# A change to a kernel

A Trainium2 kernel in raw Bass. Each change is traced through the code before it is run; then its result is given, and at the end why.

## The inputs

From the reference program:

~~~python
D_MODEL = 1024
BATCH = 1
SEQ = 256
DEPTH = 2
D_MIX = D_MODEL
HEAD_DIM = 64
A_HEADS = 6
A_DIM = A_HEADS * HEAD_DIM
IDX_HEADS = 4
IDX_DIM = 64
TOPK_MAX = 256
Q_BLOCK = 128
B_HEADS = 6
B_DK = 64
B_DV = 64
B_DIM = B_HEADS * B_DV
HGRN_CHUNK = 64
C_GROUPS = 4
C_DIM = D_MIX - A_DIM - B_DIM
C_GROUP_DIM = C_DIM // C_GROUPS
C_CHUNK = 128
ROPE_THETA = 10000.0
F_DENSE = 2816
N_EXPERTS = 8
TOP_K = 2
F_EXPERT = 3584
N_DENSE = (DEPTH + 1) // 2
N_MOE = DEPTH // 2
EPS = 1e-6
IN_WIDTHS = (A_DIM, HEAD_DIM, HEAD_DIM, IDX_HEADS * IDX_DIM, IDX_DIM, IDX_HEADS, B_HEADS * B_DK, B_HEADS * B_DK, B_HEADS * B_DV, B_HEADS * B_DV, 2 * C_DIM)
IN_DIM = sum(IN_WIDTHS)
NSA_HEADS = 6
NSA_KV_GROUPS = 2
NSA_REP = NSA_HEADS // NSA_KV_GROUPS
N_BRANCH = 3
CMP_LEN = 32
CMP_STRIDE = 16
CMP_HIDDEN = 2 * HEAD_DIM
SEL_BLOCK = 64
SEL_TOP_N = 16
WINDOW = 512
NSA_Q_BLOCK = 32
MLA_HEADS = 5
MLA_Q_RANK = 256
MLA_KV_RANK = 128
MLA_NOPE_DIM = 64
MLA_ROPE_DIM = 32
MLA_V_DIM = 64
def setup_inputs(seed=0):
    out = dict(first_inputs(seed))
    for name, value in second_inputs(seed + 1).items():
        if name != "x":
            out[name + "_2"] = value
    return out
def setup_inputs(seed=0):
    import zlib
    import numpy as np
    out = dict(_drawn_inputs(seed))
    spreads = {}
    factors = {'hgrn_out_norm': 5.238,
     'gmlp_vnorm_g': 7.005,
     'gmlp_vnorm_b': 5.12,
     'gmlp_b_s': 7.888,
     'ln1_gain_2': 2.981,
     'cmp_pos_k_2': 8.0,
     'cmp_pos_v_2': 11.847,
     'mla_q_norm_2': 8.0,
     'mla_kv_norm_2': 8.0,
     'ret_gn_gain_2': 6.437,
     'ln2_gain_2': 4.414}
    for name, (base, spread) in spreads.items():
        noise = np.random.default_rng([zlib.crc32(name.encode()), seed]).standard_normal(out[name].shape)
        drawn = base * np.exp(spread * noise) if base else spread * noise
        out[name] = __import__('jax').numpy.asarray(drawn.astype(out[name].dtype))
    for name, factor in factors.items():
        out[name] = (out[name] * factor).astype(out[name].dtype)
    return out
~~~

## The kernel

This version passes the check below. Parts that the changes do not touch are left out, as marked.

~~~python
from contextlib import ExitStack
import numpy as np
import concourse.bass as bass
from concourse import mybir
F32 = mybir.dt.float32
I32 = mybir.dt.int32
ALU = mybir.AluOpType
ACT = mybir.ActivationFunctionType
AX = mybir.AxisListType.X
P = 128
S = 256
D = 1024
KD = D // P
DEPTH = 2
HD = 64
EPS = 1e-6
NEG = -1e30
TAKEN = -3e38
TOPK = 64
F_DENSE, F_EXPERT, D_FF, NE = 2816, 3584, 4096, 8
SLOTS, SLOT = 7, 4096
C = 16
NB = S // C
NCMP = 15
CONST = {}
def constants():
# ... lines 27 to 54 left out
    def rates(theta, dim, heads, at, width=P):
# ... lines 56 to 65 left out
    end = (np.arange(NCMP) * 16 + 31)[None, None, :]
# ... lines 67 to 87 left out
def vector_rows():
    at = [0, 0, 0]
    for tile, name, rows in ((0, "c", 8), (0, "g_norm_mix", 16), (0, "g_norm_ffn", 16), (0, "g_final", 8),
                             (0, "ln1_gain_2", 16), (0, "ln2_gain_2", 16), (0, "final_gain_2", 8),
                             (0, "mla_q_norm_2", 4), (0, "mla_kv_norm_2", 2), (0, "hgrn_lb_logits", 6),
                             (1, "b_ada", 96), (2, "cmp_pos_k_2", 32), (2, "cmp_pos_v_2", 32)):
# ... lines 94 to 96 left out
    for name, rows in (("onorm", 2), ("ret_gain", 6)):
        VEC[name] = (0, at[0])
        at[0] += rows
    assert max(at) <= P
# ... lines 101 to 107 stand in the diff
    return range(3 * g, min(3 * g + 3, len(DENSE_ADA)))
def ffn_groups(width):
    return [(f, min(512, width - f)) for f in range(0, width, 512)]
def stream_items():
    before = [("ada", 0, i) for i in range(4)]
    experts, after = [], []
# ... lines 114 to 151 left out
PLACE = {item: n for n, item in enumerate(BEFORE)}
# ... lines 153 to 157 left out
    def up(self, engine, *name):
        self.last[engine] = self.last.get(engine, 0) + 1
        if name:
            assert (engine, *name) not in self.names, name
            self.names[(engine, *name)] = self.last[engine]
        return 1
    def at(self, engine, *name):
        if self.known is None:
            return 1
        return self.known[(engine, *name)]
    def now(self, engine):
        return self.last[engine]
def program(nc, given, out, known, stop=None, dumps=None):
    count = Counts(known)
    up, at, now = count.up, count.at, count.now
    with ExitStack() as ctx:
# ... lines 174 to 183 left out
        mixT = sb("mixT", [P, KD, S])
# ... lines 185 to 188 left out
        stat = sb("stat", [P, 128])
        table = sb("table", [P, 4, 2, S])
        SCR = sb("scratch", [P, 13200])
        acc = ctx.enter_context(nc.psum_tensor("acc", [P, 4, 512], F32))
        wrk = ctx.enter_context(nc.psum_tensor("wrk", [P, 4, 512], F32))
        def K(name):
            o, n = CONST[name]
            return const[:, o:o + n]
# ... lines 197 to 205 left out
        def column(name, i):
            t, r = VEC[name]
            return vec[:, t, r + i:r + i + 1]
# ... lines 209 to 215 left out
        pe_done, act_done = sem("pe_done"), sem("act_done")
        dve_done, pool_done = sem("dve_done"), sem("pool_done")
# ... lines 218 to 233 left out
        free, counts = {}, {"pe": 0, "dve": 0, "up": 0}
# ... lines 235 to 243 left out
                counts["up"] += ffn_groups(width)[item[-1]][1] // P
# ... lines 245 to 248 left out
        for n, item in enumerate(BEFORE):
            note(n, item)
        before_experts = dict(counts)
        for i, item in enumerate(EXPERTS):
# ... lines 253 to 259 left out
        for i, item in enumerate(AFTER):
# ... lines 261 to 268 left out
        def w_cols(item, width):
            return slot_of(item)[:, 0:KD * width].rearrange("p (k f) -> p k f", k=KD)
# ... lines 271 to 332 left out
        for n, item in enumerate(BEFORE):
# ... lines 334 to 338 left out
        for i, item in enumerate(AFTER):
# ... lines 340 to 357 left out
        for half in range(2):
# ... lines 359 to 412 left out
        accv = acc[:, :, :].rearrange("p b (h t) -> p (b h) t", t=S)
        T0, T1 = slice(0, P), slice(P, S)
        ident, ones, headsum = K("ident"), K("ones"), K("headsum")
        rstd = mixT[:, 0, :]
        def settle(eng, name, s):
            eng.wait_ge(s, now(name))
# ... lines 419 to 616 left out
        def root_act(act, wait, name, place):
            act.wait_ge(dve_done, wait)
            act.activation(place, place, ACT.Sqrt).then_inc(act_done, up("act", *name))
        def inverse_root_dve(dve, name, place):
            dve.wait_ge(act_done, at("act", *name))
            dve.reciprocal(place, place).then_inc(dve_done, up("dve"))
# ... lines 623 to 704 left out
        def project_act(act, tag, plan, i, bank):
# ... lines 706 to 711 left out
            lo, hi = (p0, p0 + m) if mode == "f" else (0, P)
# ... lines 713 to 716 left out
        def rope_tile_pe(pe, tag, entry, bank, bank_read, tile_ready):
            name, tile, turn, tab, p0, rows = entry
# ... lines 719 to 723 left out
        def rope_tile_dve(dve, tag, i, entry, bank, tile_ready):
            name, tile, turn, tab, p0, rows = entry
# ... lines 726 to 728 left out
            dve.tensor_tensor(a, tile, table[p0:p0 + rows, tab, 0, :], ALU.mult).then_inc(dve_done, up("dve"))
            dve.wait_ge(pe_done, at("pe", "rope", tag, name))
# ... lines 731 to 733 left out
            dve.tensor_tensor(tile, a, b, ALU.add).then_inc(dve_done, up("dve", "rope", tag, name))
# ... lines 735 to 738 left out
        def rope_dve(dve, tag, plan, ready):
            for i, entry in enumerate(plan):
                rope_tile_dve(dve, tag, i, entry, i % 2, (act_done, ready(entry[0])))
        def outproj_first_pe(pe, item, h, ms, ks):
            w = w_cols(item, 512)
            pe.wait_ge(*landing(item))
            for m in ms:
# ... lines 746 to 751 stand in the diff
                for k in ks:
                    mm = pe.matmul(accv[:, 4 * h + m, :], w[:, k, m * P:(m + 1) * P], mixT[:, k, :],
                                   start=False, stop=(k == ks[-1]), skip_group_check=True)
# ... lines 755 to 765 left out
        def out_waits(tag, items):
            return [(freed_by_pe, freeing(items[m // 4])) if m % 4 >= 2 else (pe_done, at("pe", "out", tag, m | 1))
                    for m in range(KD)]
        Z = lambda o, *shape: carve(SCR, o, *shape)
# ... lines 770 to 778 left out
        def att_scores_pe(pe, tag, pair, branches):
# ... lines 780 to 784 left out
            for t in range(2):
                for u in pair:
                    b = branches[u]
                    lo, hi = spans(b["kind"])[t]
# ... lines 789 to 823 left out
        def att_pe(pe, tag, branches, beside=lambda u: None, late=()):
            n = len(branches)
            pairs = [range(u, min(u + 2, n)) for u in range(0, n, 2)]
            att_scores_pe(pe, tag, pairs[0], branches)
            for p, pair in enumerate(pairs):
                for u in pair:
                    beside(u)
                    if p + 1 < len(pairs) and u % 2 == (p + 1 in late):
                        att_scores_pe(pe, tag, pairs[p + 1], branches)
                    if p and u % 2 == 0:
                        att_value_pe(pe, tag, pairs[p - 1], branches)
                    att_turn_pe(pe, tag, u, branches[u])
            att_value_pe(pe, tag, pairs[-1], branches)
        def att_dve(dve, tag, branches, beside=lambda u: None):
# ... lines 838 to 885 left out
        def att_act(act, tag, branches, beside=lambda u: None):
# ... lines 887 to 895 left out
            for u, b in enumerate(branches):
# ... lines 897 to 904 left out
                else:
                    ins = act.activation(a_probT[tag[0]][u % 2], wrk[:, 2 + u % 2, 0:384], ACT.Copy)
                ins.then_inc(act_done, up("act", "probT", tag, u))
        b_q, b_kk, b_f, b_g = Z(0, 3, S), Z(768, 3, S), Z(1536, 3, S), Z(2304, 3, S)
        b_i, c_u, c_v = Z(3072, 2, 384), Z(3840, 2, S), Z(4352, 2, S)
# ... lines 910 to 916 stand in the diff
            def cols(i, c, n):
# ... lines 918 to 959 stand in the diff
                        ins = dve.tensor_scalar(s_work[:, lo:hi], s_relu[0][:, lo:hi], s_iw[:, t, 0:1], None, ALU.mult)
                    else:
                        ins = dve.scalar_tensor_tensor(s_work[:, lo:hi], s_relu[h % 2][:, lo:hi], s_iw[:, t, h:h + 1],
# ... lines 963 to 971 stand in the diff
                settle(dve, "dve", dve_done)
# ... lines 973 to 978 stand in the diff
            dve.tensor_tensor(s_mask, s_mask, K("causal"), ALU.add).then_inc(dve_done, up("dve", "mask", l))
        def branches1(l):
            out = []
            for h in range(6):
                p0, j = HD * (h % 2), h // 2
# ... lines 984 to 992 stand in the diff
            return (s[:, 0:256], s[:, 256:512], s[:, 512:1024].rearrange("p (g s) -> p g s", g=4), s[0:1, 1024:1536],
                    s[:, 1536:2048].rearrange("p (g t) -> p g t", g=4))
# ... lines 995 to 1001 stand in the diff
        def gmlp_mix_pe(pe, l):
            g_row, b_row, ws, bs, wsT = gmlp_parts(l)
            pe.wait_ge(dve_done, at("dve", "wsT", l))
            pe.wait_ge(dve_done, at("dve", "cv", l))
            for j in range(2):
                for n in range(2):
                    for p in range(2):
                        i, p0 = 2 * j + p, HD * p
                        o = acc[p0:p0 + HD, j, n * P:(n + 1) * P]
                        pe.matmul(o, c_v[:, n, i * HD:(i + 1) * HD], wsT[:, i, :], start=(n == 0), stop=False, skip_group_check=True)
                for p in range(2):
                    i, p0 = 2 * j + p, HD * p
                    mm = pe.matmul(acc[p0:p0 + HD, j, 0:S].rearrange("p (n t) -> p n t", n=2), ones[0:1, 0:HD],
                                   bs[:, i * P:(i + 1) * P].unsqueeze(1).broadcast_to([1, 2, P]), start=False, stop=True,
                                   skip_group_check=True)
# ... lines 1017 to 1031 left out
        def gmlp_norm_dve(dve, l):
# ... lines 1033 to 1040 left out
            dve.tensor_tensor(c_v, c_v, g_row.unsqueeze(1).broadcast_to([P, 2, S]), ALU.mult).then_inc(dve_done, up("dve"))
            settle(dve, "dve", dve_done)
            dve.tensor_tensor(c_v, c_v, b_row.unsqueeze(1).broadcast_to([P, 2, S]), ALU.add).then_inc(dve_done, up("dve", "cv", l))
        def gmlp_turned_dve(dve, l):
            g_row, b_row, ws, bs, wsT = gmlp_parts(l)
            dve.wait_ge(pe_done, at("pe", "ws turned", l))
            dve.tensor_tensor(wsT, acc[:, 0, :].rearrange("p (g t) -> p g t", g=4),
                              K("upper").unsqueeze(1).broadcast_to([P, 4, P]), ALU.mult).then_inc(dve_done, up("dve", "wsT", l))
        def gmlp_out_dve(dve, l):
            for j in range(2):
# ... lines 1051 to 1053 left out
                    dve.wait_ge(freed_by_pe, freeing(("gmlp", l)))
                dve.tensor_tensor(mixT[:, 6 + j, :], acc[:, j, 0:S], c_u[:, j, :], ALU.mult).then_inc(dve_done, up("dve", "c out", l, j))
# ... lines 1056 to 1069 stand in the diff
        def band(j):
            n = C - j
            return n, r_qw[j % 2][:, 0:NP3 * n].rearrange("p (a c) -> p a c", c=n)
        def band_psum(j, half):
            n = C - j
            return wrk[:, 2 * (j % 2) + half, 0:24 * n]
        wrkv = wrk[:, :, :].rearrange("p b (h t) -> p (b h) t", t=S)
        def turn_values_pe(pe, l):
            pe.wait_ge(act_done, at("act", "proj", ("1", l), "bi1"))
            for a in range(3):
                for t in range(2):
                    mm = pe.transpose(wrkv[:, a, t * P:(t + 1) * P], b_i[:, t, a * P:(a + 1) * P], ident)
            mm.then_inc(pe_done, up("pe", "v turned", l))
# ... lines 1083 to 1100 left out
        def kv_pe(pe, l, a):
# ... lines 1102 to 1106 left out
            for t in range(2):
                for turn in range(2):
                    for h in range(2):
                        r = HD * ((h + turn) % 2)
                        mm = pe.matmul(acc[HD * h:HD * h + HD, 2 + r // HD, S * t:S * t + S], r_kT[r:r + HD, 2 * a + t, HD * h:HD * h + HD],
                                       r_pick[(4 * a + 2 * h + t) % 8][r:r + HD].rearrange("p b v -> p (b v)"), start=True, stop=True,
                                       skip_group_check=True)
            mm.then_inc(pe_done, up("pe", "kv", l, a))
        def kv_act(act, l, a):
            if a == 2:
                act.wait_ge(dve_done, at("dve", "c out", l, 1))
            act.wait_ge(pe_done, at("pe", "kv", l, a))
            by_half = r_state[a].rearrange("p v (t r b) -> p r t b v", t=2, r=2)
            for r in range(2):
                act.activation(by_half[:, r], acc[:, 2 + r, :].rearrange("p (t b v) -> p t b v", t=2, v=HD), ACT.Copy)\
                   .then_inc(act_done, up("act", "kv", l, a) if r else up("act"))
        def wide_decays_pool(pool, l):
            pool.wait_ge(dve_done, at("dve", "whole", l))
# ... lines 1125 to 1146 stand in the diff
        def block_keys_act(act, l, j):
            act.wait_ge(dve_done, at("dve", "w", l, j))
            act.activation(grid(r_kdec)[:, :, C - 1 - j:C - j], grid(r_w[j % 2])[:, :, C - 1:C], ACT.Copy)\
               .then_inc(act_done, up("act", "kdec", l) if j == C - 1 else up("act", "kdec part", l, j))
        def turned_keys_act(act, l):
            act.wait_ge(pe_done, at("pe", "k turned", l))
# ... lines 1153 to 1159 stand in the diff
            for a in range(3):
                dve.wait_ge(act_done, at("act", "proj", ("1", l), f"bf{a}"))
                dve.tensor_scalar(b_f[:, a, :], b_f[:, a, :], stat[:, 24 + a:25 + a], lower[:, l, a:a + 1], ALU.mult, ALU.add)\
                   .then_inc(dve_done, up("dve"))
                dve.tensor_scalar(b_kk[:, a, :], b_kk[:, a, :], stat[:, 24 + a:25 + a], None, ALU.mult)\
                   .then_inc(dve_done, up("dve", "w", l, 0) if a == 2 else up("dve"))
            settle(dve, "dve", dve_done)
            dve.tensor_copy(grid(r_p)[:, :, 0:1], grid(b_f)[:, :, 0:1]).then_inc(dve_done, up("dve"))
        def weigh_dve(dve, l, j):
            f, q, p = grid(b_f), grid(b_q), grid(r_p)
            n, qw = band(j)
            if j:
                settle(dve, "dve", dve_done)
                if j >= 2:
                    dve.wait_ge(act_done, at("act", "kdec part", l, j - 2))
                dve.tensor_tensor(grid(r_w[j % 2])[:, :, j:C], grid(r_w[(j - 1) % 2])[:, :, j - 1:C - 1], f[:, :, j:C], ALU.mult)\
                   .then_inc(dve_done, up("dve", "w", l, j))
                dve.tensor_tensor(p[:, :, j:j + 1], p[:, :, j - 1:j], f[:, :, j:j + 1], ALU.mult).then_inc(dve_done, up("dve"))
                settle(dve, "dve", dve_done)
            if j >= 2:
                dve.wait_ge(pe_done, at("pe", "band", l, j - 2))
            dve.tensor_tensor(qw, q[:, :, j:C], grid(r_w[j % 2])[:, :, j:C], ALU.mult).then_inc(dve_done, up("dve", "qw", l, j))
        def band_dve(dve, l, j):
            v = grid(r_v)
            if j == 0:
                dve.wait_ge(act_done, at("act", "v", l))
            dve.wait_ge(pe_done, at("pe", "band", l, j))
# ... lines 1187 to 1190 left out
            for half in range(2):
                dve.tensor_tensor(o[:, 24 * half:24 * half + 24, :], band_psum(j, half).rearrange("p (a c) -> p a c", c=n),
                                  v[:, 24 * half:24 * half + 24, 0:n], ALU.mult)\
                   .then_inc(dve_done, up("dve", "band", l, j) if half else up("dve"))
            if j:
                settle(dve, "dve", dve_done)
                dve.tensor_tensor(grid(r_o)[:, :, j:C], grid(r_o)[:, :, j:C], o, ALU.add)\
                   .then_inc(dve_done, up("dve", "band end", l) if j == C - 1 else up("dve"))
        def whole_decays_dve(dve, l):
# ... lines 1200 to 1204 left out
            dve.tensor_tensor(r_p, r_p, b_q, ALU.mult).then_inc(dve_done, up("dve", "whole", l))
        def picks_dve(dve, l, a):
            if a == 2:
                dve.wait_ge(pe_done, at("pe", "kv", l, 0))
            for n in range(4 * a, 4 * a + 4):
                h, t = n % 4 // 2, n % 2
                dve.tensor_tensor(r_pick[n % 8], K("blocks4").unsqueeze(2).broadcast_to([P, 4, HD]),
                                  b_i[:, t, (2 * a + h) * HD:(2 * a + h + 1) * HD].unsqueeze(1).broadcast_to([P, 4, HD]),
                                  ALU.mult).then_inc(dve_done, up("dve", "pick", l, n))
        def states_dve(dve, l, a):
            dve.wait_ge(act_done, at("act", "kv", l, a))
            dve.wait_ge(pool_done, at("pool", "wide", l, a))
            wide = r_wide[a].rearrange("p v b -> p (v b)")
            for i in range(HD // SCAN):
                part = r_state[a][:, SCAN * i:SCAN * (i + 1), :].rearrange("p v b -> p (v b)")
                dve.tensor_tensor_scan(part, wide, part, 0.0, ALU.mult, ALU.add)\
                   .then_inc(dve_done, up("dve", "states", l, a) if i == HD // SCAN - 1 else up("dve"))
        def head_sum_dve(dve, l):
            for a in range(3):
# ... lines 1224 to 1240 stand in the diff
            return {"dense": 0, "moe": F_DENSE // P, "mlp": F_DENSE // P + NE * UP_TILES + l * (D_FF // P)}[kind]
        def group_base(kind, l):
# ... lines 1243 to 1246 left out
        def ffn_up_pe(pe, g, width, items, base, gbase, beside=lambda j: None):
# ... lines 1248 to 1327 left out
            return lambda k: (dve_done, at("dve", "residual", tag, k))
        def x_ready(l):
# ... lines 1330 to 1347 stand in the diff
        def number1(l, name):
            return steps1(l).index(name)
        def bank1(n):
            return n % 4 if n < FIRST_BESIDE else 2 + n % 2
        def bank1_read(l, n, bank):
            users = [i for i in range(n) if bank1(i) == bank]
            return step1_read(l, users[-1]) if users else None
        def step1_read(l, n):
            kind, _, name = steps1(l)[n].partition(" ")
# ... lines 1357 to 1370 left out
        def step1_pe(pe, l, step):
            n = number1(l, step)
            kind, _, name = step.partition(" ")
# ... lines 1374 to 1384 left out
            else:
                i, entry, ready = rope1_entry(l, name)
                rope_tile_pe(pe, ("1", l), entry, bank, bank_read, ready)
        def step1_act(act, l, step):
            n = number1(l, step)
# ... lines 1390 to 1395 stand in the diff
            elif kind == "a":
                ada_vec_act(act, int(name), bank1(n))
        def step1_dve(dve, l, step):
            n = number1(l, step)
            kind, _, name = step.partition(" ")
            if kind == "r":
                i, entry, ready = rope1_entry(l, name)
                rope_tile_dve(dve, ("1", l), i, entry, bank1(n), ready)
            elif kind == "s":
                ada_mods_dve(dve, int(name), int(name), acc[:, bank1(n), 0:4])
        ATTENDED, RECURRENT = (0, 1, 2, 6, 7), (3, 4, 5)
        head_mods = wrk[:, 2, 0:16]
        def block1_pe(pe, l):
            tag = ("1", l)
            norm_pe(pe, ("mix", l))
            if l == 0:
                pe.wait_ge(act_done, at("act", "x"))
                for i in range(5):
                    if i < 4:
                        ada_vec_pe(pe, i, 2 + i % 2, (act_done, at("act", "ada parts", i - 2)) if i >= 2 else None)
                    if i == 3:
# ... lines 1417 to 1449 stand in the diff
                outproj_last_pe(pe, tag, items[h], h, RECURRENT)
            norm_pe(pe, ("ffn", l))
        def block1_act(act, l):
            tag = ("1", l)
            def head_parts():
                if l == 0:
                    tables_act(act)
# ... lines 1457 to 1485 stand in the diff
            tag = ("1", l)
# ... lines 1487 to 1489 left out
            if l == 0:
# ... lines 1491 to 1509 stand in the diff
                    weigh_dve(dve, l, j + 1)
                if j == C - 2:
                    whole_decays_dve(dve, l)
# ... lines 1513 to 1537 stand in the diff
        m_h = Z(3072, 2, D)
# ... lines 1539 to 1604 left out
                dve.tensor_tensor(m_cmp[2 + t], m_cmp[2 + t], K("before").rearrange("p (a b) -> p a b", a=NE), ALU.mult)\
# ... lines 1606 to 1649 left out
            dve.tensor_tensor(o_same, o_same, K("before").rearrange("p (a b) -> p a b", a=NE), ALU.mult).then_inc(ordered, 1)
# ... lines 1651 to 2061 left out
            def cols(i, c, n):
                return lambda k: w[i][:, k, c:c + n]
# ... lines 2064 to 2199 left out
        STEPS = STEPS_FIRST + tuple(step for steps in BESIDE for step in steps)
# ... lines 2201 to 2453 left out
            def beside(u):
                for n in steps_beside(u):
                    step_pe(pe, l, n)
# ... lines 2457 to 2478 left out
            def beside(u):
                for n in steps_beside(u):
                    step_act(act, l, n)
                if u == LATENTS_AT:
                    latent_squares_act(act, l)
                if u == LATENTS_AT + 2:
                    root_act(act, at("dve", "latent mean squares", l), ("latent root", l), l_tmp[:, 0:512])
                if u == SHARED_KEY_AT:
                    shared_key_act(act, l)
# ... lines 2488 to 2502 left out
            def beside(u):
                if u == LATENTS_AT + 3:
                    latents_dve(dve, l)
                for n in steps_beside(u):
                    step_dve(dve, l, n)
# ... lines 2508 to 2617 left out
    _, count = written(None, arrays, _bacc)
    nc, _ = written(count.names, arrays, _bacc)
    r = _run(nc, [{f"in_{name}_dram": a for name, a in arrays.items()}], core_ids=[0])
    return r.results[0]["out_0_dram"]
~~~

## The check

Each version is built for the chip and then run in the instruction-level simulator with its race detector on. The run must end, and the outputs must be finite and agree with the reference within bounds. A version can fail by a data race, a semaphore race, a deadlock, NaN or inf, wrong values, a read of memory that it has not written, or a refusal by the build. The simulator fills memory that was never written with NaN and refuses most reads of bytes that still belong to an earlier tile. The race detector takes semaphore waits and drains, with what follows from them, as order. Queue order serves between TensorE's matmuls and transposes, except in the row-tile case below; on another engine it does not order a compute instruction's write after an earlier compute instruction's read, whatever the distance. It also counts as data races, when nothing orders them, two engines on one PSUM bank and 32-partition quadrant, reads included; two matmuls from different row tiles of one tiling mode into one bank and quadrant; and two Pool instructions in which different Q7 cores both read or both write the same 16 partitions, the cores being counted from each operand's start partition. A wait on an engine's compute instruction covers its earlier compute instructions. Most reads of SBUF or PSUM bytes last written under another tensor's name are refused, padding included.

## Change 1, to the kernel above

~~~diff
--- before.py
+++ after.py
@@ -101,7 +101,7 @@
 vector_rows()
 IN1 = [(0, 512), (512, 836), (836, 1220), (1220, 1604), (1604, 1988), (1988, 2372), (2372, 2884)]
 IN2 = [(0, 512), (512, 1024), (1024, 1426), (1426, 1906), (1906, 2226), (2226, 2546), (2546, 2866)]
-IN1_ORDER = (1, 0, 3, 2, 4, 6, 5)
+IN1_ORDER = (4, 3, 2, 6, 1, 0, 5)
 ADA_BY_PE = 10
 DENSE_ADA = [(0, 10), (0, 11)] + [(1, i) for i in range(12)]
 def dense_ada(g):
@@ -746,6 +746,11 @@
                 for k in ks:
                     pe.matmul(accv[:, 4 * h + m, :], w[:, k, m * P:(m + 1) * P], mixT[:, k, :],
                               start=(k == ks[0] and m % 2 == 0), stop=False, skip_group_check=True)
+        def outproj_more_pe(pe, item, h, ms, ks):
+            w = w_cols(item, 512)
+            for m in ms:
+                for k in ks:
+                    pe.matmul(accv[:, 4 * h + m, :], w[:, k, m * P:(m + 1) * P], mixT[:, k, :], start=False, stop=False, skip_group_check=True)
         def outproj_last_pe(pe, tag, item, h, ks):
             w = w_cols(item, 512)
             for m in range(4):
@@ -910,7 +915,7 @@
         s_q, s_k, s_iq, s_ik = Z(4864, 3, S), Z(5632, 1, S), Z(5888, 2, S), Z(6400, 1, S)
         s_v, s_iw = Z(6656, 2, HD), Z(6784, 2, 4)
         s_mask, s_work = Z(6800, 384), Z(7184, 384)
-        s_relu = [Z(7568, 384), Z(7952, 384)]
+        s_relu = [Z(2304, 384), Z(2688, 384)]
         def plan1(l):
             items = [("in1", l, i) for i in range(len(IN1))]
             w = [w_cols(items[i], b - a) for i, (a, b) in enumerate(IN1)]
@@ -918,42 +923,51 @@
                 return lambda k: w[i][:, k, c:c + n]
             def both(tile, scale=1.0):
                 return [(tile[HD * p:HD * p + HD, 0, :], ACT.Copy, scale) for p in range(2)]
-            plan = [(f"iq{j}", items[1], "f", cols(1, P * j, P), P, 0, [(s_iq[:, j, :], ACT.Copy, 1.0)]) for j in range(2)]
+            plan = [(f"bi{t}", items[4], f"t{t}", cols(4, 0, 384), 384, 0, [(b_i[:, t, :], ACT.Copy, 1.0)]) for t in range(2)]
+            plan += [(f"bf{j}", items[3], "f", cols(3, P * j, P), P, 0,
+                      [(b_f[:, j, :], ACT.Sigmoid, 1.0), (b_kk[:, j, :], ACT.Sigmoid, -1.0)]) for j in range(3)]
+            plan += [(f"bq{j}", items[2], "f", cols(2, P * j, P), P, 0, [(b_q[:, j, :], ACT.Copy, 1.0)]) for j in range(3)]
+            plan += [(f"cv{t}", items[6], f"t{t}", cols(6, 256, 256), 256, 0, [(c_v[:, t, :], ACT.Gelu, 1.0)]) for t in range(2)]
+            plan += [(f"cu{j}", items[6], "f", cols(6, P * j, P), P, 0, [(c_u[:, j, :], ACT.Gelu, 1.0)]) for j in range(2)]
+            plan += [(f"iq{j}", items[1], "f", cols(1, P * j, P), P, 0, [(s_iq[:, j, :], ACT.Copy, 1.0)]) for j in range(2)]
             plan += [("ik", items[1], "f", cols(1, 256, HD), HD, 0, both(s_ik))]
             plan += [(f"iw{t}", items[1], f"t{t}", cols(1, 320, 4), 4, 0, [(s_iw[:, t, :], ACT.Copy, 0.5)]) for t in range(2)]
             plan += [("ak", items[0], "f", cols(0, 384, HD), HD, HD, both(s_k))]
             plan += [(f"aq{j}", items[0], "f", cols(0, P * j, P), P, 0, [(s_q[:, j, :], ACT.Copy, 1.0)]) for j in range(3)]
             plan += [(f"av{t}", items[0], f"t{t}", cols(0, 448, HD), HD, 0, [(s_v[:, t, :], ACT.Copy, 1.0)]) for t in range(2)]
-            plan += [(f"bf{j}", items[3], "f", cols(3, P * j, P), P, 0,
-                      [(b_f[:, j, :], ACT.Sigmoid, 1.0), (b_kk[:, j, :], ACT.Sigmoid, -1.0)]) for j in range(3)]
-            plan += [(f"bq{j}", items[2], "f", cols(2, P * j, P), P, 0, [(b_q[:, j, :], ACT.Copy, 1.0)]) for j in range(3)]
-            plan += [(f"bi{t}", items[4], f"t{t}", cols(4, 0, 384), 384, 0, [(b_i[:, t, :], ACT.Copy, 1.0)]) for t in range(2)]
-            plan += [(f"cv{t}", items[6], f"t{t}", cols(6, 256, 256), 256, 0, [(c_v[:, t, :], ACT.Gelu, 1.0)]) for t in range(2)]
-            plan += [(f"cu{j}", items[6], "f", cols(6, P * j, P), P, 0, [(c_u[:, j, :], ACT.Gelu, 1.0)]) for j in range(2)]
             plan += [(f"bg{j}", items[5], "f", cols(5, P * j, P), P, 0, [(b_g[:, j, :], ACT.Silu, 1.0)]) for j in range(3)]
             return plan
         def rope1(l):
             tiles = [("iq0", s_iq[:, 0, :]), ("iq1", s_iq[:, 1, :]), ("ik", s_ik[:, 0, :]), ("ak", s_k[:, 0, :])]
             tiles += [(f"aq{j}", s_q[:, j, :]) for j in range(3)]
             return [(name, tile, "turn64", 0, 0, P) for name, tile in tiles]
-        def index_pe(pe, l):
-            pe.wait_ge(dve_done, at("dve", "rope", ("1", l), "ik"))
-            for h in range(4):
-                p0 = HD * (h % 2)
-                q, k = s_iq[p0:p0 + HD, h // 2, :], s_ik[p0:p0 + HD, 0, :]
-                pe.matmul(wrk[:, h, 0:P], q[:, T0], k[:, T0], start=True, stop=True)
-                pe.matmul(wrk[:, h, P:384], q[:, T1], k[:, 0:S], start=True, stop=True)\
-                  .then_inc(pe_done, up("pe", "index", l, h))
-        def index_act(act, l):
-            for h in range(4):
+        def index_pe(pe, l, pair):
+            if pair == 0:
+                pe.wait_ge(dve_done, at("dve", "rope", ("1", l), "ik"))
+                for b in range(2):
+                    pe.wait_ge(*bank1_read(l, FIRST_BESIDE, b))
+            for h in (2 * pair, 2 * pair + 1):
+                if pair:
+                    pe.wait_ge(act_done, at("act", "index", l, h - 2))
+            for part in range(2):
+                for h in (2 * pair, 2 * pair + 1):
+                    p0 = HD * (h % 2)
+                    q, k = s_iq[p0:p0 + HD, h // 2, :], s_ik[p0:p0 + HD, 0, :]
+                    if part == 0:
+                        pe.matmul(acc[:, h % 2, 0:P], q[:, T0], k[:, T0], start=True, stop=True)
+                    else:
+                        pe.matmul(acc[:, h % 2, P:384], q[:, T1], k[:, 0:S], start=True, stop=True)\
+                          .then_inc(pe_done, up("pe", "index", l, h))
+        def index_act(act, l, pair):
+            for h in (2 * pair, 2 * pair + 1):
                 act.wait_ge(pe_done, at("pe", "index", l, h))
                 if h >= 2:
                     act.wait_ge(dve_done, at("dve", "index", l, h - 2))
-                act.activation(s_relu[h % 2], wrk[:, h, 0:384], ACT.Relu, scale=IDX_SCALE).then_inc(act_done, up("act", "index", l, h))
+                act.activation(s_relu[h % 2], acc[:, h % 2, 0:384], ACT.Relu, scale=IDX_SCALE).then_inc(act_done, up("act", "index", l, h))
         IDX_SCALE = float(HD) ** -0.5
         QT = ((0, P), (P, 384))
-        def index_dve(dve, l):
-            for h in range(4):
+        def index_dve(dve, l, pair):
+            for h in (2 * pair, 2 * pair + 1):
                 dve.wait_ge(act_done, at("act", "index", l, h))
                 for t, (lo, hi) in enumerate(QT):
                     if h == 0:
@@ -963,9 +977,10 @@
                                                        s_work[:, lo:hi], ALU.mult, ALU.add)
                     ins.then_inc(dve_done, up("dve", "index", l, h) if t else up("dve"))
                 settle(dve, "dve", dve_done)
-            dve.tensor_tensor(s_work, s_work, K("causal"), ALU.add).then_inc(dve_done, up("dve"))
-        def topk_dve(dve, l):
-            for _ in range(TOPK // 8):
+            if pair:
+                dve.tensor_tensor(s_work, s_work, K("causal"), ALU.add).then_inc(dve_done, up("dve"))
+        def topk_rounds_dve(dve, n):
+            for _ in range(n):
                 settle(dve, "dve", dve_done)
                 for t, (lo, hi) in enumerate(QT):
                     dve.max(stat[:, 8 * t:8 * t + 8], s_work[:, lo:hi]).then_inc(dve_done, up("dve"))
@@ -973,6 +988,7 @@
                 for t, (lo, hi) in enumerate(QT):
                     dve.match_replace(s_work[:, lo:hi], stat[:, 8 * t:8 * t + 8], s_work[:, lo:hi], TAKEN)\
                        .then_inc(dve_done, up("dve"))
+        def topk_mask_dve(dve, l):
             settle(dve, "dve", dve_done)
             dve.tensor_scalar(s_mask, s_work, TAKEN / 2, NEG, ALU.is_gt, ALU.mult).then_inc(dve_done, up("dve"))
             settle(dve, "dve", dve_done)
@@ -984,9 +1000,9 @@
                 out.append(dict(q=s_q[p0:p0 + HD, j, :], k=s_k[p0:p0 + HD, 0, :], v=lambda t: s_v[:, t, :], mask=s_mask, head=h,
                                 kind="causal", scale=float(HD) ** -0.5, gate=None, first=True, last=True, p0=p0,
                                 place=mixT[p0:p0 + HD, j, :],
-                                ready=[(dve_done, at("dve", "rope", ("1", l), "aq2")), (act_done, at("act", "index", l, 3))] if h == 0 else [],
+                                ready=[(dve_done, at("dve", "rope", ("1", l), "aq2")), (dve_done, at("dve", "band end", l))] if h == 0 else [],
                                 mask_ready=[(dve_done, at("dve", "mask", l))] if h == 0 else [],
-                                v_ready=[bank1_read(l, FIRST_BESIDE, b) for b in range(2)] if h == 0 else []))
+                                v_ready=[(act_done, at("act", "kT", l))] if h == 0 else []))
             return out
         def gmlp_parts(l):
             s = slot_of(("gmlp", l))
@@ -995,7 +1011,8 @@
         def gmlp_turn_pe(pe, l):
             g_row, b_row, ws, bs, wsT = gmlp_parts(l)
             pe.wait_ge(*landing(("gmlp", l)))
-            pe.wait_ge(dve_done, at("dve", "head out", ("1", l), 5))
+            for h in range(2, 4):
+                pe.wait_ge(act_done, at("act", "index", l, h))
             for i in range(4):
                 mm = pe.transpose(acc[:, 0, i * P:(i + 1) * P], ws[:, i, :], ident)
             mm.then_inc(pe_done, up("pe", "ws turned", l))
@@ -1056,14 +1073,15 @@
         def grid(v):
             return v.rearrange("p a (b c) -> p (a b) c", c=C)
         NP3 = 3 * NB
-        r_w = [b_kk, Z(6800, 3, S)]
-        r_kdec, r_v = Z(7568, 3, S), Z(8336, 3, S)
+        r_w = [b_kk, Z(7568, 3, S)]
+        r_kdec, r_v = mixT[:, 0:3, :], Z(8336, 3, S)
         r_qw = [Z(9104, 768), Z(9872, 768)]
         r_t, r_p, r_o = Z(10640, 3, S), Z(11408, 3, S), mixT[:, 3:6, :]
         r_state = [flat_h[:, 0:1024].rearrange("p (v b) -> p v b", b=NB), flat_h[:, 1024:2048].rearrange("p (v b) -> p v b", b=NB),
                    Z(3840, HD, NB)]
-        r_kT = Z(4864, 6, P)
-        r_pick = [Z(o + 256 * i, 4, HD) for o in (5632, 12176) for i in range(4)]
+        r_kT, r_squares = Z(7568, 6, P), Z(1536, 3, S)
+        r_pick = [Z(o, 4, HD) for o in (12176, 12432, 12688, 12944, 10640, 10896, 11152, 1536)]
+        r_root = stat[:, 112:124]
         r_whole = stat[:, 64:64 + NP3].rearrange("p (a b) -> p a b", b=NB)
         SCAN = HD // 2
         r_wide = [Z(512 * a, SCAN, NB) for a in range(3)]
@@ -1125,22 +1143,32 @@
             pool.wait_ge(act_done, at("act", "kdec", l))
             for a in range(3):
                 pool.tensor_copy(r_wide[a], r_whole[:, a, :].unsqueeze(1).broadcast_to([P, SCAN, NB])).then_inc(pool_done, up("pool", "wide", l, a))
-        def inter_pe(pe, l):
+        def inter_pe(pe, l, a):
+            pe.wait_ge(dve_done, at("dve", "states", l, a))
+            if a == 0:
+                pe.wait_ge(act_done, at("act", "kv", l, 2))
+            for b in range(1, NB):
+                for h in range(2):
+                    rows = slice(HD * h, HD * h + HD)
+                    mm = pe.matmul(accv[rows, 4 + a, b * C:(b + 1) * C], r_state[a][rows, :, b - 1],
+                                   r_p[rows, a, b * C:(b + 1) * C], start=True, stop=True, skip_group_check=True)
+            mm.then_inc(pe_done, up("pe", "inter", l, a))
+        def head_sums_pe(pe, l):
+            pe.wait_ge(act_done, at("act", "o squares", l))
+            for t in range(2):
+                for a in range(3):
+                    mm = pe.matmul(wrk[:, 0, 6 * t + 2 * a:6 * t + 2 * a + 2], r_squares[:, a, t * P:(t + 1) * P], headsum[:, 0:P:HD],
+                                   start=True, stop=True, skip_group_check=True)
+            mm.then_inc(pe_done, up("pe", "o sums", l))
+        def head_roots_pe(pe, l):
+            pe.wait_ge(dve_done, at("dve", "o roots", l))
             for a in range(3):
-                pe.wait_ge(dve_done, at("dve", "states", l, a))
-                if a == 0:
-                    pe.wait_ge(act_done, at("act", "kv", l, 2))
-                for b in range(1, NB):
-                    for h in range(2):
-                        rows = slice(HD * h, HD * h + HD)
-                        mm = pe.matmul(accv[rows, 4 + a, b * C:(b + 1) * C], r_state[a][rows, :, b - 1],
-                                       r_p[rows, a, b * C:(b + 1) * C], start=True, stop=True, skip_group_check=True)
-                mm.then_inc(pe_done, up("pe", "inter", l, a))
-        def head_norm_pe(pe, l):
-            pe.wait_ge(act_done, at("act", "o squares", l))
-            for half in range(2):
-                mm = pe.matmul(wrk[:, half, 0:384], headsum, r_qw[1][:, 384 * half:384 * (half + 1)], start=True, stop=True)
-            mm.then_inc(pe_done, up("pe", "o sums", l))
+                for t in range(2):
+                    at_ = 6 * t + 2 * a
+                    mm = pe.matmul(wrk[:, 1 + a // 2, (a % 2) * S + t * P:(a % 2) * S + (t + 1) * P],
+                                   r_root[:, at_:at_ + 2].unsqueeze(2).broadcast_to([P, 2, HD]), ident, start=True, stop=True,
+                                   skip_group_check=True)
+            mm.then_inc(pe_done, up("pe", "o roots", l))
         def turned_values_act(act, l):
             act.wait_ge(pe_done, at("pe", "v turned", l))
             act.activation(r_v, wrkv[:, 0:3, :], ACT.Copy).then_inc(act_done, up("act", "v", l))
@@ -1153,7 +1181,8 @@
             act.activation(r_kT.rearrange("p (a t) d -> p a (t d)", t=2), accv[:, 0:3, :], ACT.Copy).then_inc(act_done, up("act", "kT", l))
         def head_squares_act(act, l):
             act.wait_ge(dve_done, at("dve", "o", l))
-            act.activation(r_qw[1], r_o.rearrange("p a t -> p (a t)"), ACT.Square).then_inc(act_done, up("act", "o squares", l))
+            act.activation(r_squares, r_o, ACT.Square).then_inc(act_done, up("act", "o squares", l))
+            root_act(act, at("dve", "o mean square", l), ("o root", l), r_root)
         def gates_dve(dve, l):
             dve.tensor_scalar(stat[:, 24:27], lower[:, l, :], -1.0, 1.0, ALU.mult, ALU.add).then_inc(dve_done, up("dve"))
             settle(dve, "dve", dve_done)
@@ -1224,17 +1253,20 @@
                 dve.wait_ge(pe_done, at("pe", "inter", l, max(a, 1)))
                 dve.tensor_tensor(r_o[:, a, C:S], r_o[:, a, C:S], accv[:, 4 + a, C:S], ALU.add)\
                    .then_inc(dve_done, up("dve", "o", l) if a == 2 else up("dve"))
-        def head_mean_dve(dve, l):
+        def head_norm_dve(dve, l):
+            dve.wait_ge(act_done, at("act", "o squares", l))
+            settle(dve, "dve", dve_done)
+            dve.scalar_tensor_tensor(r_o, r_o, column("onorm", l), b_g, ALU.mult, ALU.mult).then_inc(dve_done, up("dve"))
             dve.wait_ge(pe_done, at("pe", "o sums", l))
-            rt = r_t.rearrange("p a t -> p (a t)").rearrange("p (h n) -> p h n", h=2)
-            dve.tensor_scalar(rt, wrk[:, 0:2, 0:384], 1.0 / HD, EPS, ALU.mult, ALU.add).then_inc(dve_done, up("dve", "o mean square", l))
-        def head_norm_dve(dve, l):
-            inverse_root_dve(dve, ("o root", l), r_t)
-            settle(dve, "dve", dve_done)
-            dve.tensor_tensor(r_o, r_o, r_t, ALU.mult).then_inc(dve_done, up("dve"))
-            settle(dve, "dve", dve_done)
-            dve.scalar_tensor_tensor(mixT[:, 3:6, :], r_o, column("onorm", l), b_g, ALU.mult, ALU.mult)\
-               .then_inc(dve_done, up("dve", "b out", l))
+            dve.tensor_scalar(r_root, wrk[:, 0, 0:12], 1.0 / HD, EPS, ALU.mult, ALU.add).then_inc(dve_done, up("dve", "o mean square", l))
+            dve.wait_ge(act_done, at("act", "o root", l))
+            dve.reciprocal(r_root, r_root).then_inc(dve_done, up("dve", "o roots", l))
+            dve.wait_ge(pe_done, at("pe", "o roots", l))
+            settle(dve, "dve", dve_done)
+            for lo, hi in ((0, 2), (2, 3)):
+                n = (hi - lo) * S
+                dve.tensor_tensor(mixT[:, 3 + lo:3 + hi, :], r_o[:, lo:hi, :], wrk[:, 1 + lo // 2, 0:n].rearrange("p (a t) -> p a t", t=S), ALU.mult)\
+                   .then_inc(dve_done, up("dve", "b out", l) if lo else up("dve"))
         F_ACT = Z(0, 8, S)
         F_SIL = Z(2048, 4, S)
         def tile_base(kind, l):
@@ -1330,18 +1362,19 @@
             return residual_of(("ffn", 0)) if l else (lambda k: (act_done, at("act", "x")))
         def act_from(wait_names):
             return lambda name: at("act", "proj", wait_names, name)
-        BEFORE_INDEX = ("p iq0", "p iq1", "p ik", "r iq0", "p iw0", "r iq1", "p iw1", "r ik", "p aq0", "r ak")
-        AFTER_INDEX = ("p aq1", "r aq0", "p aq2", "r aq1", "p av0", "p av1", "p bf0", "p bf1", "p bf2", "r aq2")
-        BESIDE_HEADS = (("p bq0",), ("p bq1",), ("p bq2",), ("p bi0",), ("p bi1",), ("p cv0",))
-        BESIDE_BANDS = ({0: ("p cv1",), 1: ("p cu0",), 2: ("p cu1",), 3: ("a 4",), 4: ("s 4",), 5: ("a 5",), 6: ("p bg0", "s 5"), 8: ("p bg1",),
-                         9: ("p bg2",), 10: ("a 6",), 11: ("a 7", "s 6"), 12: ("a 8", "s 7"), 13: ("a 9", "s 8"), 14: ("s 9",)},
-                        {0: ("p cv1",), 1: ("p cu0",), 2: ("p cu1",), 5: ("p bg0",), 8: ("p bg1",), 9: ("p bg2",)})
-        STATS_AT, CENTRED_AT, WS_TURNED_AT, WS_MIXED_AT, PICKS_AT = 2, 4, 4, 7, 14
-        FIRST_BESIDE = len(BEFORE_INDEX) + len(AFTER_INDEX)
+        FIRST_STEPS = ("p bi0", "p bi1", "p bf0", "p bf1", "p bf2", "p bq0", "p bq1", "p bq2")
+        BESIDE_BANDS = [{0: ("p cv0",), 1: ("p cv1",), 2: ("p cu0",), 3: ("p cu1",), 4: ("p iq0",), 5: ("p iq1", "r iq0"), 6: ("p ik", "r iq1"),
+                         7: ("p iw0", "p iw1", "r ik"), 8: ("p aq0", "r ak"), 9: ("p aq1", "r aq0"), 10: ("p aq2", "r aq1"),
+                         11: ("p av0", "r aq2", "p av1")} for _ in range(DEPTH)]
+        BESIDE_BANDS[0].update({12: ("a 4", "a 5"), 13: ("s 4", "p bg0", "s 5"), 14: ("p bg1", "p bg2"),
+                                15: ("a 6", "a 7", "s 6", "a 8", "s 7", "a 9", "s 8", "s 9")})
+        BESIDE_BANDS[1].update({13: ("p bg0",), 14: ("p bg1",), 15: ("p bg2",)})
+        STATS_AT, CENTRED_AT, WS_TURNED_AT, WS_MIXED_AT = 3, 5, 11, 12
+        INDEXED_AT = {8: 0, 9: 1}
+        ROUNDS_AT = {10: 1, 11: 1, 12: 1, 13: 1, 14: 2, 15: 2}
+        FIRST_BESIDE = len(FIRST_STEPS)
         def steps1(l):
-            steps = BEFORE_INDEX + AFTER_INDEX
-            for names in BESIDE_HEADS:
-                steps += names
+            steps = FIRST_STEPS
             for j in range(C):
                 steps += BESIDE_BANDS[l].get(j, ())
             return steps
@@ -1390,6 +1423,8 @@
             kind, _, name = step.partition(" ")
             if kind == "p":
                 plan, i = plan1_place(l, name)
+                if name == "bg0":
+                    act.wait_ge(dve_done, at("dve", "index", l, 3))
                 project_act(act, ("1", l), plan, i, bank1(n))
                 if name == "ik":
                     project_act(act, ("1", l), plan, plan1_place(l, "ak")[1], bank1(n))
@@ -1417,33 +1452,36 @@
                         vec_pe(pe)
                     if i:
                         ada_sum_pe(pe, i - 1, head_mods[:, 4 * i - 4:4 * i], None)
-            for step in BEFORE_INDEX:
+            for step in FIRST_STEPS:
                 step1_pe(pe, l, step)
-            index_pe(pe, l)
-            for step in AFTER_INDEX:
-                step1_pe(pe, l, step)
-            def beside(u):
-                for step in BESIDE_HEADS[u]:
-                    step1_pe(pe, l, step)
-            att_pe(pe, tag, branches1(l), beside)
-            turn_values_pe(pe, l)
+                if step == "p bf0":
+                    turn_values_pe(pe, l)
             for j in range(C):
                 band_pe(pe, l, j)
+                if j == WS_TURNED_AT:
+                    gmlp_turn_pe(pe, l)
                 for step in BESIDE_BANDS[l].get(j, ()):
                     step1_pe(pe, l, step)
-                if j == WS_TURNED_AT:
-                    gmlp_turn_pe(pe, l)
+                if j in INDEXED_AT:
+                    index_pe(pe, l, INDEXED_AT[j])
                 if j == WS_MIXED_AT:
                     gmlp_mix_pe(pe, l)
             turn_keys_pe(pe, l)
-            for a in range(3):
-                kv_pe(pe, l, a)
+            def beside(u):
+                if u < 3:
+                    kv_pe(pe, l, u)
+                else:
+                    inter_pe(pe, l, u - 3)
+            att_pe(pe, tag, branches1(l), beside)
             items = out_items("out1", l)
-            outproj_first_pe(pe, items[0], 0, range(4), ATTENDED)
-            inter_pe(pe, l)
             pe.wait_ge(dve_done, at("dve", "o", l))
-            outproj_first_pe(pe, items[1], 1, range(2), ATTENDED)
-            head_norm_pe(pe, l)
+            outproj_first_pe(pe, items[1], 1, range(0, 2), ATTENDED[3:])
+            head_sums_pe(pe, l)
+            pe.wait_ge(dve_done, at("dve", "head out", ("1", l), 5))
+            outproj_first_pe(pe, items[0], 0, range(2), ATTENDED)
+            head_roots_pe(pe, l)
+            outproj_first_pe(pe, items[0], 0, range(2, 4), ATTENDED)
+            outproj_more_pe(pe, items[1], 1, range(0, 2), ATTENDED[:3])
             outproj_first_pe(pe, items[1], 1, range(2, 4), ATTENDED)
             pe.wait_ge(dve_done, at("dve", "b out", l))
             for h in range(2):
@@ -1457,29 +1495,26 @@
                     for i in range(4):
                         ada_vec_act(act, i, 2 + i % 2)
             norm_act(act, ("mix", l), x_ready(l), gain_col(2 * l), mod_col(l, 0), None, [(dve_done, at("dve", "gain", l, 0))], head_parts)
-            for step in BEFORE_INDEX:
-                step1_act(act, l, step)
-            index_act(act, l)
-            for step in AFTER_INDEX:
-                step1_act(act, l, step)
             if l == 0:
                 lower_act(act)
-            def beside(u):
-                for step in BESIDE_HEADS[u]:
-                    step1_act(act, l, step)
-            att_act(act, tag, branches1(l), beside)
-            turned_values_act(act, l)
+            for step in FIRST_STEPS:
+                step1_act(act, l, step)
+                if step == "p bf0":
+                    turned_values_act(act, l)
             for j in range(C):
                 for step in BESIDE_BANDS[l].get(j, ()):
                     step1_act(act, l, step)
+                if j in INDEXED_AT:
+                    index_act(act, l, INDEXED_AT[j])
                 if j == STATS_AT:
                     root_act(act, at("dve", "cv variance", l), ("cv root", l), stat[:, 20:22])
                 block_keys_act(act, l, j)
             turned_keys_act(act, l)
-            for a in range(3):
-                kv_act(act, l, a)
+            def beside(u):
+                if u < 3:
+                    kv_act(act, l, u)
+            att_act(act, tag, branches1(l), beside)
             head_squares_act(act, l)
-            root_act(act, at("dve", "o mean square", l), ("o root", l), r_t)
             norm_act(act, ("ffn", l), residual_of(("mix", l)), gain_col(2 * l + 1), mod_col(l, 24),
                      None, [(dve_done, at("dve", "gain", l, 1))])
         def block1_dve(dve, l):
@@ -1491,19 +1526,9 @@
                 vec_dve(dve)
                 ada_mods_dve(dve, 0, 3, head_mods)
                 gain_dve(dve, 0, 0)
-            for step in BEFORE_INDEX:
-                step1_dve(dve, l, step)
-            index_dve(dve, l)
-            for step in AFTER_INDEX:
-                if step == "r aq2":
-                    topk_dve(dve, l)
-                    if l == 0:
-                        lower_dve(dve)
-                step1_dve(dve, l, step)
-            def beside(u):
-                if u == 1:
-                    gates_dve(dve, l)
-            att_dve(dve, tag, branches1(l), beside)
+            if l == 0:
+                lower_dve(dve)
+            gates_dve(dve, l)
             weigh_dve(dve, l, 0)
             for j in range(C):
                 if j + 1 < C:
@@ -1513,25 +1538,29 @@
                 band_dve(dve, l, j)
                 for step in BESIDE_BANDS[l].get(j, ()):
                     step1_dve(dve, l, step)
+                if j in INDEXED_AT:
+                    index_dve(dve, l, INDEXED_AT[j])
                 if j == STATS_AT:
                     gmlp_stats_dve(dve, l)
                 if j == CENTRED_AT:
                     gmlp_norm_dve(dve, l)
-                if j == WS_TURNED_AT + 1:
+                if j == WS_TURNED_AT:
                     gmlp_turned_dve(dve, l)
-                if j == WS_MIXED_AT + 1:
+                if j == WS_MIXED_AT:
                     gmlp_out_dve(dve, l)
-                if j == PICKS_AT:
-                    picks_dve(dve, l, 0)
-                    picks_dve(dve, l, 1)
+                topk_rounds_dve(dve, ROUNDS_AT.get(j, 0))
+            topk_mask_dve(dve, l)
+            picks_dve(dve, l, 0)
             if l == 0:
                 gain_dve(dve, 0, 1)
-            states_dve(dve, l, 0)
-            picks_dve(dve, l, 2)
-            for a in range(1, 3):
-                states_dve(dve, l, a)
-            head_sum_dve(dve, l)
-            head_mean_dve(dve, l)
+            def beside(u):
+                if u < 2:
+                    picks_dve(dve, l, u + 1)
+                elif u < 5:
+                    states_dve(dve, l, u - 2)
+                else:
+                    head_sum_dve(dve, l)
+            att_dve(dve, tag, branches1(l), beside)
             head_norm_dve(dve, l)
             residual_dve(dve, ("mix", l), mod_col(l, 16), out_waits(tag, out_items("out1", l)))
             norm_dve(dve, ("ffn", l))
~~~

### Trace

1. Hunks in order.
- `IN1_ORDER` becomes (4,3,2,6,1,0,5).
- `outproj_more_pe` is new, with no start flag.
- `s_relu` moves to 2304..3072, which is `b_g`.
- `plan1` is reordered.
- `index_*` splits into pairs and uses acc banks 0 and 1.
- `topk` splits into rounds and a mask.
- `branches1` has new `ready` and `v_ready`.
- `gmlp_turn_pe` waits on `index` 2 and 3.
- `r_w[1]` moves to 7568, `r_kdec` to `mixT[:, 0:3]`, `r_kT` to 7568, `r_squares` to 1536, `r_root` to stat 112:124. `r_pick` moves.
- `inter_pe` goes per `a`; the head norm goes through [P,12] sums and a PE broadcast.
- The schedule tables change, `bg0` gains a wait, and the blocks are reordered: bands first, attention beside kv, inter and states.

2. Weight order. Consumption is bi(4), bf(3), bq(2), cv/cu(6), iq..iw(1), a*(0), bg(5), equal to `IN1_ORDER`. Around it the PE runs a4, a5 (j=12), gmlp mix (j=12), bg2 (j=14), a6 (j=15). Formerly a4(3), a5(5), mix(7), bg2(9), a6(10). The relative order is the same, so the slot counts agree.

3. Scratch map. `s_mask` 6800..7184, `s_work` 7184..7568, `r_w[1]` 7568..8336, `r_v` ..9104, `r_qw` ..10640, `r_t` ..11408, `r_p` ..12176, picks 0-3 ..13200. This ends at 13200, exactly the size. Picks 4-6 lie in `r_t`, pick 7 in `b_f`. Does a DVE write of pick 4 follow the band's read of `r_t` unordered? `topk_rounds_dve` at j=15 settles after `band end`, which orders it. `picks_dve` 2 rewrites picks 0-3 after `("pe","kv",l,0)`.

4. `s_relu` against `b_g`. `index_act` writes it and DVE reads it. `bg0` is written only after `dve.index 3`: `act.wait_ge(dve_done, at("dve", "index", l, 3))`. bg1 and bg2 follow on ACT.

5. `r_kT` over `r_w[1]`. The last readers are `qw` 15 on DVE and `block_keys_act` 15. PE band 15 needs `qw` 15, turn_keys follows it on the PE, and ACT waits for `k turned`. Ordered.

6. `r_kdec` in `mixT[:, 0:3]`, which holds `rstd`. The first write waits for `("dve","w",l,0)`, behind projections that need the finished norm. Head outputs overwrite it only after value matmuls, which stand behind turn_keys on the PE. Those bytes carry one tensor name, and all 16 columns are filled over j.

7. Index on acc 0 and 1. Pair 0: h=0 uses rows 0..63 and bank 0, h=1 rows 64..127 and bank 1. Each bank sees one row tile. Pair 1 waits for ACT `index` 0 and 1. The earlier users n<8 are waited on by `bank1_read(l, FIRST_BESIDE, b)`. Later steps use banks 2 and 3. `gmlp_turn_pe` waits for ACT 2 and 3, and the mix waits for `wsT`. turn_keys follows `kdec`, which follows DVE `w` 15, issued at j=14 after `c out` at j=12.

8. Top-k rounds: 1+1+1+1+2+2 = 8 = 64/8. `causal` is added at pair 1 (j=9), and each round begins with a settle.

9. Band loop, cycles. At j=5 the PE runs band 5, p iq1, r iq0; DVE runs weigh 6, band 5, r iq0. At j=11 the PE turns ws before its steps, and DVE takes it after `r aq2`. At j=3 the ACT root waits for the DVE variance of j=3, while DVE's next need is `kdec part` 2, then 3 at weigh 5. ACT issues part 3 after the root, and DVE has already given the variance by then. At j=15 the order a6,a7,s6,a8,s7,a9,s8,s9 never needs more than two parts. No cycle is found.

10. Attention beside kv. PE u=0: kv 0, scores of pair 1, turn 0; u=1: kv 1; u=2: kv 2, value of pair 0; u=3..5: inter 0..2. DVE: picks 0 first, then picks 1, picks 2 (needs kv 0), states 0..2, head sum. inter 0 needs states 0 (DVE u=2) and ACT kv 2 (u=2), and neither needs a later PE item in the printed lines. wrk is safe through `band end`; the value banks acc 0 and 1 through `kT`. `r_state[0:2]` overlay the h tile after all projections, and `r_state[2]` waits for `c out`. Pool's `r_wide` 0..1536 waits for `whole`, issued after weigh 15, and for `kdec`.

11. Hidden overlays. The attention tiles (770 to 778), the rope temporaries (726 to 728) and the stat columns of attention are left out. `ready` on `band end` fits tiles in 8336..10640, the part that the new picks avoid. No printed line shows a clash.

12. Output projection. Bank 2 (m 0,1 of item 1) starts with k=6 at m=0 after DVE `o`, adds 7, then `outproj_more_pe` adds 0..2 with `start=False`, and the last adds 3..5. Every k is used once. m=1 finds its bits cleared by m=0's start, as the Trainium skill's PSUM page states. Banks 0 and 1 wait for `head out` 5, which covers the value reads. Bank 3 starts after `o`, when inter 2 has been read.

13. Head norm. The sums go to wrk bank 0, column 6t+2a+h, with `headsum[:, 0:P:HD]` giving two columns. DVE takes /64+EPS, ACT the root, DVE the reciprocal. The PE multiplies the broadcast root (2x64 columns) by `ident`, giving out[(h,d), token]. Banks: a=0,1 in bank 1, a=2 in bank 2, and DVE reads them so. The in-place product on `r_o` waits for `o squares`, which also covers `b_g`; a settle precedes the second product. The 3-D stationary with step 0 still has one start and step/count pairs, which the SBUF page's operand form can hold; the builder's shape check is not printed.

14. Moved `lower_dve`. It now stands directly before `gates_dve`, whose first instruction reads `lower[:, l, :]` with no leading settle. Formerly rope and attention stood between. VectorE's drain does not make a same-engine read-after-write safe, says the VectorE page. Is there a wait? `lower_dve` is left out. It may end in a settle, or write row 0 before an inner one. This stays open, without a proven fault.

15. Weighing. No printed line gives a certain fault. A data race at `lower_dve`/`gates_dve` in layer 0 or in a hidden temporary would rank first among the possible ones. The riskiest printed access is `r_pick[4..6]` over `r_t`, closed by the settle in `topk_rounds_dve`. The forecast is a pass, with a data race as the main alternative.

Verdict before the run: it passes the check (chance of passing: 66 in 100).

### Result

The version was refused by the build.

~~~text
AssertionError: matmul: the stationary operand (lhsT) lowers to [[128, 128], [1, 2], [0, 64]], which must be a [K, M] pattern with exactly one free dimension (got 3 dims including the partition dim); slice or rearrange lhsT so its free dims merge (the compiler back end: "RHS AP can only have one free dimension")
  line 2606, in program: @block.tensor
  line 2609, in _: block1_pe(pe, 0)
  line 1482, in block1_pe: head_roots_pe(pe, l)
  line 1168, in head_roots_pe: mm = pe.matmul(wrk[:, 1 + a // 2, (a % 2) * S + t * P:(a % 2) * S + (t + 1) * P],
~~~

## Trying a fix

The message is about `lhsT` in `head_roots_pe`. `stat` has rows of 128 elements, so `[128, 128]` is its partition step and count. `r_root[:, at_:at_ + 2].unsqueeze(2).broadcast_to([P, 2, HD])` adds `[1, 2]` for the two heads and `[0, 64]` for 64 repeats. Steps 1 and 0 cannot merge, while a stationary operand may have one free dimension. The change's own broadcast set this off; step 13 left the shape check open. The repair needs one stationary column repeated 64 times for each head. Two matmuls per `a` and `t`, writing partitions 0..63 and 64..127, supply this without scratch space or another copy. The other printed stationary operands, `r_squares[:, a, t * P:(t + 1) * P]` and `r_state[a][rows, :, b - 1]` among them, already have one free dimension.

~~~diff
--- before.py
+++ after.py
@@ -1165,8 +1165,9 @@
             for a in range(3):
                 for t in range(2):
-                    at_ = 6 * t + 2 * a
-                    mm = pe.matmul(wrk[:, 1 + a // 2, (a % 2) * S + t * P:(a % 2) * S + (t + 1) * P],
-                                   r_root[:, at_:at_ + 2].unsqueeze(2).broadcast_to([P, 2, HD]), ident, start=True, stop=True,
-                                   skip_group_check=True)
+                    for h in range(2):
+                        at_ = 6 * t + 2 * a + h
+                        mm = pe.matmul(wrk[HD * h:HD * h + HD, 1 + a // 2, (a % 2) * S + t * P:(a % 2) * S + (t + 1) * P],
+                                       r_root[:, at_:at_ + 1].broadcast_to([P, HD]), ident, start=True, stop=True,
+                                       skip_group_check=True)
             mm.then_inc(pe_done, up("pe", "o roots", l))
         def turned_values_act(act, l):
~~~

Each stationary operand becomes a partition dimension and `[0, 64]`, so the shape rule holds. All twelve matmuls contract over 128 partitions, hence share one row tile; the heads write separate quadrants, and no output accumulates. The last one still raises `o roots`, covering the earlier ones. No space is added. The builder's treatment of a zero step stays unprinted, and the refusal hid everything after it, including the open `lower_dve` order of step 14. A pass is somewhat likelier than not. Chance of passing: 62 in 100.

The patched version read memory that it had not written, or went out of bounds.

~~~text
RuntimeError: Attempt to read data for sbuf tensor scratch (id: 19) accessed memory that's uninitialized
~~~

### A second try, on top of the first

The build now passes, so the first cause and patch held; the run reaches a fault that the refusal hid. The message names `scratch` but no tile. `b_q` lies there at 0..768. `gates_dve` waits for `bf0` to `bf2`, and `weigh_dve` 0 then reads `b_q` for `qw` without any wait. In `FIRST_STEPS` ACT writes `bq0` to `bq2` after `bf2`. Attention formerly stood before the weighing, and its waits on ACT likely covered those copies. The reordered `block1_dve` removed that cover. The repair must wait for `bq2` before `weigh_dve` 0; ACT's earlier compute instructions follow from it. The same move put `lower_dve` directly before `gates_dve`, whose first instruction reads `lower` without a settle, as step 14 noted, so a settle is added there.

~~~diff
--- before.py
+++ after.py
@@ -1530,5 +1530,7 @@
             if l == 0:
                 lower_dve(dve)
+                settle(dve, "dve", dve_done)
             gates_dve(dve, l)
+            dve.wait_ge(act_done, at("act", "proj", ("1", l), "bq2"))
             weigh_dve(dve, l, 0)
             for j in range(C):
~~~

The wait puts all three `b_q` copies before the first weighing read, and later reads follow it on the DVE. ACT reaches `bq2` without needing a band or a gate, so no printed cycle arises. The settle waits only for increments already issued. Scratch use and names stay as they are. Other orders once supplied by attention may be missing in left-out lines, notably rope temporaries and stat columns, so a further race remains the main risk. Chance of passing: 70 in 100.

The patched version passed the check.

The pass confirms the first patch and, with it, the `bq2` wait, which cures the read. The settle was not needed: the first patched run executed `gates_dve` without it and met no data race on `lower`. No part of the change is undone; the one instruction of `weigh_dve` 0 reads all of `b_q`, so it needs all three copies in any case. The wait could also stand inside `weigh_dve` at `j == 0`. The patched version was not run on a chip.

## Why change 1 failed

The rule that decides the refusal is the message's own: a stationary operand has exactly one free dimension. Two free dimensions with counts above 1 merge into one only when the outer step equals the inner step times the inner count; here the outer step is 1, and 0 × 64 = 0. The old `head_norm_pe` kept it, because its stationary operand was the plain `headsum`.

The second fault falls under the rule that engines run unsynchronized and only a wait orders a read on one after a write on another. A wait on an ACT compute instruction covers ACT's earlier compute instructions, not the later ones, so the wait for `bf2` says nothing of `bq0`.

On a chip. The build refuses this version, so no program exists and nothing reaches a chip.

The trace in hindsight. Step 13 reached the right line and closed it wrongly: "still has one start and step/count pairs, which the SBUF page's operand form can hold". A general operand form was taken as permission for a matmul's stationary operand, although the step conceded that the shape check was not printed. The other printed stationary operands each have one free dimension. That contrast was visible, though the rule itself is the builder's.

Step 9 looked for cycles in the band loop and passed over the first read of `b_q`. `FIRST_STEPS` puts `"p bq0"` after `"p bf2"`, and the printed lines of `weigh_dve` hold no wait for `j == 0`, so the missing order could be found before the run. Step 15 is therefore false where it says "No printed line gives a certain fault" and where it calls `r_pick[4..6]` over `r_t` the riskiest printed access.

Step 14 asked the right kind of question, about an order lost when work moves, but only of `lower`. That question is settled by the first patched run, which had no such settle: it executed `gates_dve` and stopped only at the `b_q` read of `weigh_dve` 0, with no data race on `lower`.

To carry over. When a change adds a broadcast stationary operand, write its step and count pairs and see that the free dimensions merge into one. When work moves earlier, find the wait for each tensor's first read in the new order.
